# Final store issued from the Activation queue, with a handshake semaphore ahead of the closing clear

A Trainium2 kernel in Tile, reviewed for correctness before it was run.

## The reference

~~~python
import numpy as np
def setup_inputs():
    batch, seq, dim = 32, 512, 1024
    return {
        "x": np.random.randn(batch, seq, dim).astype(np.float32),
    }
def reference(x: np.ndarray) -> np.ndarray:
    relu_x = np.maximum(x, 0)
    return np.sum(relu_x, axis=-1).astype(np.float32)
import numpy as _np_drawn
_drawn = setup_inputs
def setup_inputs():
    _np_drawn.random.seed(223192317)
    return _drawn()
~~~

## The kernel before

This version passed the check below.

~~~python
import concourse.bass as bass
import concourse.tile as tile
from concourse import mybir
F32 = mybir.dt.float32
RELU = mybir.ActivationFunctionType.Relu
MAX, ADD = mybir.AluOpType.max, mybir.AluOpType.add
P = 128
ROWS = 16
NBUF = 3
TWO = [[16], [16], [8, 8], [8, 8], [8, 8], [7, 7], []]
ACT = [0, 0, 0, 0, 0, 2, 8]
DVE = [0, 0, 0, 0, 0, 0, 8]
TAIL = [8, 4]
HEAD, MIDDLE = 254, 518
LAST_DVE, LAST_ACT = 252, 151
MIDDLE_ACT, END_ACT = 214, 321
EARLY = 1
def kernel_body(tc: tile.TileContext, x: bass.AP, out: bass.AP):
    nc = tc.nc
    sems = Semaphores(tc)
    tc.close()
    tc.compile()
    nc.cur_bb = nc.bb_map[tc.start_bb_name]
    body = nc.cur_bb.bb.instructions
    ends = list(body)
    body.clear()
    n_stores = relu_sum(nc, sems, x, out)
    body.extend(ends)
    nc.cur_bb = nc.bb_map[tc.start_bb_name + "_end"]
    nc.cur_bb.bb.instructions.clear()
    nums = sorted(s.num for s in (*sems.loads, sems.act, sems.dve))
    cleared = range(nums[0], nums[-1] + 1)
    assert len(cleared) == len(nums)
    nc.sync.sem_clear(cleared)
    nc.sync.wait_ge(sems.stored, 16 * n_stores).then_inc(sems.stored, -16 * n_stores)
    open_without_barrier(tc, EARLY)
class Semaphores:
    def __init__(self, tc: tile.TileContext):
        n = len(TWO) + len(TAIL) + 4
        self.loads = [tc.alloc_semaphore(f"load{i}") for i in range(n)]
        self.act = tc.alloc_semaphore("act")
        self.dve = tc.alloc_semaphore("dve")
        self.end = self.loads[-1]
        self.stored = tc.alloc_semaphore("stored")
def relu_sum(nc, sems: Semaphores, x: bass.AP, out: bass.AP):
    x_flat = x.flatten_outer_dims()
    N, D = x_flat.shape
    NT = N // P
    NB = len(TWO)
    assert N == P * NT == P * ROWS * (NB + 1)
    assert sum(TAIL) == ROWS - 4
    assert HEAD + MIDDLE + LAST_DVE == D and HEAD == 2 + LAST_DVE
    bufs = [nc.alloc_sbuf_tensor(f"io{i}", [P, ROWS, D], F32) for i in range(NBUF)]
    res = nc.alloc_sbuf_tensor("res", [P, NT], F32)
    n_last = LAST_DVE + LAST_ACT
    last = nc.alloc_sbuf_tensor("last", [P, 2 + n_last + 2], F32)
    N1 = P * ROWS
    xf = x_flat[:N1].rearrange("(p m) d -> p m d", p=P)
    xv = x_flat[N1:].rearrange("(p m) d -> p m d", p=P)
    o_flat = out.rearrange("b s -> (b s)")
    of = o_flat[:N1].rearrange("(p m) -> p m", p=P)
    ov = o_flat[N1:].rearrange("(p m) -> p m", p=P)
    def rows(m, n):
        if m < ROWS:
            return xf[:, m : m + n, :]
        return xv[:, m - ROWS : m - ROWS + n, :]
    def sums(m, n):
        if m < ROWS:
            return of[:, m : m + n], res[:, m : m + n]
        return ov[:, m - ROWS : m - ROWS + n], res[:, m : m + n]
    n_load = n_act = n_dve = n_store = 0
    def load(dst, src, after=None):
        nonlocal n_load
        dma = nc.sync.dma_start(out=dst, in_=src)
        if after:
            dma.wait_op(sems.dve, after[1], "sem-ge")
        dma.then_inc(sems.loads[n_load], 16)
        n_load += 1
        return sems.loads[n_load - 1]
    def store(m, n, act, sem, count):
        nonlocal n_store
        dst, src = sums(m, n)
        if act:
            nc.sync.wait_ge(sems.act, act)
        nc.sync.dma_start(out=dst, in_=src).wait_op(sem, count, "sem-ge").then_inc(
            sems.stored, 16
        )
        n_store += 1
    def act_part(ap, accum_out, after):
        nc.scalar.activation(out=ap, in_=ap, func=RELU, accum_out=accum_out).wait_op(
            *after, "sem-ge"
        ).then_inc(sems.end, 1)
    def dve_part(ap, accum_out, after):
        i = nc.vector.tensor_scalar(
            out=ap,
            in0=ap,
            scalar1=0.0,
            scalar2=None,
            op0=MAX,
            op1=ADD,
            accum_out=accum_out,
        )
        if after is not None:
            i.wait_op(*after, "sem-ge")
        i.then_inc(sems.end, 1)
    def clamp(ap, loaded):
        nonlocal n_act
        if n_act == 0:
            nc.scalar.preload_act_table(RELU).wait_op(loaded, 16, "sem-ge")
            loaded = None
        i = nc.scalar.activation(out=ap, in_=ap, func=RELU)
        if loaded is not None:
            i.wait_op(loaded, 16, "sem-ge")
        i.then_inc(sems.act, 1)
        n_act += 1
    def total(ap, m, n):
        nonlocal n_dve
        nc.vector.tensor_reduce(
            out=res[:, m : m + n], in_=ap, axis=mybir.AxisListType.X, op=ADD
        ).wait_op(sems.act, n_act, "sem-ge").then_inc(sems.dve, 1)
        n_dve += 1
    def act_row(ap, accum_out, loaded):
        nonlocal n_act
        i = nc.scalar.activation(out=ap, in_=ap, func=RELU, accum_out=accum_out)
        if loaded is not None:
            i.wait_op(loaded, 16, "sem-ge")
        i.then_inc(sems.act, 1)
        n_act += 1
    def dve_row(ap, accum_out, loaded):
        nonlocal n_dve
        i = nc.vector.tensor_scalar(
            out=ap,
            in0=ap,
            scalar1=0.0,
            scalar2=None,
            op0=MAX,
            op1=ADD,
            accum_out=accum_out,
        )
        if loaded is not None:
            i.wait_op(loaded, 16, "sem-ge")
        i.then_inc(sems.dve, 1)
        n_dve += 1
    freed = []
    m = 0
    for j in range(NB):
        buf = bufs[j % NBUF]
        loaded = load(buf[:, :, :], rows(m, ROWS), j >= NBUF and freed[j - NBUF])
        c = 0
        act_waits = dve_waits = loaded
        for n in TWO[j]:
            clamp(buf[:, c : c + n, :], act_waits)
            total(buf[:, c : c + n, :], m + c, n)
            act_waits = None
            c += n
        for _ in range(ACT[j]):
            act_row(buf[:, c, :], res[:, m + c : m + c + 1], act_waits)
            act_waits = None
            c += 1
        for _ in range(DVE[j]):
            dve_row(buf[:, c, :], res[:, m + c : m + c + 1], dve_waits)
            dve_waits = None
            c += 1
        assert c == ROWS
        freed.append((n_act, n_dve))
        m += ROWS
    buf = bufs[NB % NBUF]
    c = 0
    for n in TAIL:
        loaded = load(
            buf[:, c : c + n, :], rows(m, n), None if c else freed[NB - NBUF]
        )
        for i in range(n):
            if i % 2 == 0 or (n == 8 and i == 7):
                act_row(buf[:, c, :], res[:, m : m + 1], loaded if i == 0 else None)
            else:
                dve_row(buf[:, c, :], res[:, m : m + 1], loaded if i == 1 else None)
            c += 1
            m += 1
    flat = buf[:, :, :].rearrange("p c d -> p (c d)")
    src = rows(m, 4).rearrange("p c d -> p (c d)")
    at = c * D
    head = 2 * D + HEAD
    middle = head + MIDDLE
    end = middle + n_last
    loaded = load(flat[:, at : at + head], src[:, :head])
    act_row(buf[:, c, :], res[:, m : m + 1], loaded)
    sums_act = n_act
    dve_row(buf[:, c + 1, :], res[:, m + 1 : m + 2], loaded)
    sums_dve = n_dve
    clamped = flat[:, at + 2 * D : at + head]
    nc.gpsimd.tensor_scalar(
        out=clamped, in0=clamped, scalar1=0.0, scalar2=None, op0=MAX
    ).wait_op(loaded, 16, "sem-ge").then_inc(sems.end, 1)
    for lo, hi, n, first, second in (
        (end, 4 * D, END_ACT, 2 + n_last, 3 + n_last),
        (head, middle, MIDDLE_ACT, 0, 1),
    ):
        loaded = load(flat[:, at + lo : at + hi], src[:, lo:hi])
        act_part(flat[:, at + lo : at + lo + n], last[:, first : first + 1], (loaded, 16))
        dve_part(flat[:, at + lo + n : at + hi], last[:, second : second + 1], (loaded, 16))
    loaded = load(last[:, 2 : 2 + n_last], src[:, middle:end])
    assert loaded is sems.end
    store(0, ROWS, freed[0][0], sems.dve, freed[0][1])
    store(ROWS, NT - ROWS - 2, sums_act, sems.dve, sums_dve)
    all_there = (sems.end, 16 + 5)
    nc.vector.scalar_tensor_tensor(
        out=clamped,
        in0=last[:, : 2 + LAST_DVE],
        scalar=0.0,
        in1=clamped,
        op0=MAX,
        op1=ADD,
        accum_out=res[:, NT - 2 : NT - 1],
    ).wait_op(*all_there, "sem-ge").then_inc(sems.end, 1)
    act_part(last[:, 2 + LAST_DVE :], res[:, NT - 1 : NT], all_there)
    store(NT - 2, 2, 0, sems.end, 16 + 5 + 2)
    return n_store
def open_without_barrier(tc: tile.TileContext, n_loads: int):
    SP = mybir.EngineType.SP
    blocks = tc.nc.main_func.blocks
    opening = blocks[0].instructions
    body = next(b for b in blocks if b.name == tc.start_bb_name).instructions
    for i in list(opening):
        if isinstance(i, (mybir.InstDrain, mybir.InstEventSemaphore)):
            opening.remove(i)
    loads = [i for i in body if i.engine == SP][:n_loads]
    for i in loads:
        assert isinstance(i, mybir.InstDMACopy)
        body.remove(i)
    at = next(n for n, i in enumerate(opening) if i.engine == SP)
    opening[at:at] = loads
_INS = ['x']
_OUTS = [((32, 512), 'float32')]
def kernel(**inputs):
    import numpy as _np
    import concourse.bacc as _bacc
    import concourse.tile as _tile
    from concourse import mybir as _mybir
    from concourse.bass_utils import run_bass_kernel_spmd as _run
    nc = _bacc.Bacc("TRN2", target_bir_lowering=False, num_devices=1)
    arrays, args = {}, []
    for name in _INS:
        a = _np.ascontiguousarray(inputs[name])
        if a.dtype.kind in "iu":
            a = a.astype(_np.int64)
        arrays[f"in_{name}_dram"] = a
        args.append(nc.dram_tensor(f"in_{name}_dram", a.shape, _mybir.dt.from_np(a.dtype), kind="ExternalInput").ap())
    for i, (shape, dtype) in enumerate(_OUTS):
        dt = _mybir.dt.from_np(_np.dtype(dtype))
        args.append(nc.dram_tensor(f"out_{i}_dram", shape, dt, kind="ExternalOutput").ap())
    with _tile.TileContext(nc) as tc:
        kernel_body(tc, *args)
    r = _run(nc, [arrays], core_ids=[0])
    got = tuple(r.results[0][f"out_{i}_dram"] for i in range(len(_OUTS)))
    return got[0]
~~~

## The change

The last two columns of sums are stored by a DMA issued from ScalarE, the engine that produces one of them, instead of from SP. SP used to be held by that store before it cleared the semaphores, so a new semaphore `issued` now tells SP that ScalarE has passed its wait on `sems.end`. SP takes `issued` back to zero, clears the load, `act` and `dve` semaphores, and waits for all three stores on `stored` as before. The aim is a shorter tail after the last sums are ready.

~~~diff
--- before.py
+++ after.py
@@ -41,8 +41,9 @@
         self.act = tc.alloc_semaphore("act")
         self.dve = tc.alloc_semaphore("dve")
         self.end = self.loads[-1]
         self.stored = tc.alloc_semaphore("stored")
+        self.issued = tc.alloc_semaphore("issued")
 def relu_sum(nc, sems: Semaphores, x: bass.AP, out: bass.AP):
     x_flat = x.flatten_outer_dims()
     N, D = x_flat.shape
     NT = N // P
@@ -213,10 +214,15 @@
         op1=ADD,
         accum_out=res[:, NT - 2 : NT - 1],
     ).wait_op(*all_there, "sem-ge").then_inc(sems.end, 1)
     act_part(last[:, 2 + LAST_DVE :], res[:, NT - 1 : NT], all_there)
-    store(NT - 2, 2, 0, sems.end, 16 + 5 + 2)
-    return n_store
+    dst, src = sums(NT - 2, 2)
+    nc.scalar.dma_start(out=dst, in_=src).wait_op(
+        sems.end, 16 + 5 + 2, "sem-ge"
+    ).then_inc(sems.stored, 16)
+    nc.scalar.sem_inc(sems.issued, 1)
+    nc.sync.wait_ge(sems.issued, 1).then_inc(sems.issued, -1)
+    return n_store + 1
 def open_without_barrier(tc: tile.TileContext, n_loads: int):
     SP = mybir.EngineType.SP
     blocks = tc.nc.main_func.blocks
     opening = blocks[0].instructions
~~~

## The check

The check is the build for the chip, then a run in the instruction-level simulator with its race detector on. The run must end, and the outputs must be finite and agree with the reference within bounds. The ways it can end:

A. it passes
B. a data race: two accesses to the same memory (SBUF, PSUM or DRAM) that nothing orders, a PSUM bank conflict among them
C. a semaphore race: a wait that different increments can meet, or an increment or clear that is not ordered with a wait and can change what the wait sees
D. deadlock or hang: instructions wait on each other for ever, whether the build finds the cycle, the simulator stops, or the run times out
E. NaN or inf turns up in an output or on the way
F. wrong values: finite, but they differ from the reference by more than the check allows
G. a read of memory that was never written or still holds another tile's data, or an access out of bounds
H. the build refuses the kernel: no space, an operand or instruction that the hardware rules do not allow, or a check of the builder such as low-precision accumulation
I. the chip stops the program with an error

## The review, before the run

**Clear of `sems.end` against the new wait on it (highest risk).** `sems.end` is `loads[-1]`, so `nc.sync.sem_clear(cleared)` zeroes it. In the old version SP itself waited for `sems.end >= 23` in its last store. Now ScalarE waits, and a clear that came too early would leave it waiting for ever.

The order is now ScalarE `dma_start(...).wait_op(sems.end, 23)`, then `nc.scalar.sem_inc(sems.issued, 1)`, then SP `wait_ge(sems.issued, 1)`, then `sem_clear`. A DMA's semaphore wait is held by the issuing sequencer before dispatch, as the Trainium skill page "DMA: Bandwidth & Descriptors" states. The `sem_inc` behind it therefore cannot run until 23 has been seen. The old version relied on the same property on SP, where a store's wait preceded the clear, and it passed.

`sem_inc` does not signal that the DMA is complete, and it need not. It only has to show that the wait has been passed. Completion is counted on `stored`.

**Count on `end`.**
- The last load gives 16, GpSimd 1, the two `act_part` calls 2 and the two `dve_part` calls 2, which makes 21.
- The final `scalar_tensor_tensor` and `act_part` wait for 21 and add 2, which makes 23.
- No subset of the increments reaches 23, so both columns of `res` are written when the store starts. ScalarE's own accumulator write is covered by its increment, not by program order alone.

**Other waits on cleared semaphores.** GpSimd's wait, the DVE waits and the ScalarE waits on loads, `act`, `dve` and `end` all precede increments that are part of the 23. SP inherits that order through `issued`. SP's own waits come earlier in its program.

**`stored`.** `store` now runs twice, and `return n_store + 1` gives 3. The final wait is for 48, with 2 × 16 from SP's DMAs and 16 from ScalarE's. Partial completions across two queues cannot make 48 without all three stores being complete. The decrement of 48 returns it to zero.

**`issued`.** There is one increment of 1, one wait for 1 and one decrement of 1 in the same SP instruction. It ends at zero and is rightly left out of the clear. It is allocated after `stored`, so `loads`, `act` and `dve` stay contiguous and `assert len(cleared) == len(nums)` holds.

**Deadlock.** SP issues all loads and both remaining stores before it waits for `issued`. ScalarE needs nothing from SP after the loads. There is no cycle.

**Data.** `sums(NT - 2, 2)` gives `res[:, 126:128]` and `ov[:, 110:112]`, the same slices as before. The second SP store covers columns 16 to 125, so neither SBUF nor DRAM ranges overlap. The dtype is F32 on both sides, so nothing is cast and a hardware queue may carry it.

**Opening block.** `open_without_barrier` strips event-semaphore instructions only from `blocks[0]`. The new ones are in the body block, so they survive. The first SP instruction in the body is still the first load, so the assertion on `InstDMACopy` holds.

**End block.** The `issued` wait is in the body, before SP's closing instructions from `ends`. `sem_clear` is in the following block, so program order on SP is kept.

**Numerics and uninitialised reads.** No arithmetic or buffer write changed.

**Least trust.** The `sem_inc` and `issued` handshake carries the whole ordering between two engines. It depends on the builder accepting a bare `sem_inc` on ScalarE and on the detector ordering it after the preceding DMA's wait. Both are consistent with how the old SP sequence was treated.

Chances: A 85%, B 2%, C 5%, D 2%, E 0.5%, F 0.5%, G 0.5%, H 4%, I 0.5%.

Forecast: A.

## The result

The version passed the check. It also gave the right result on a Trainium2 chip.

## An earlier try

An earlier version of this change failed with a semaphore race:

~~~text
SemaphoreRace: SP (I-163) clears semaphore 109:load9 from 16 to 0 and is not ordered after Pool (I-148)'s wait for it >= 16, which this update can make false again: on hardware the wait may pass before that, after it, or never.
~~~

From that version to this one:

~~~diff
--- before.py
+++ after.py
@@ -42,6 +42,7 @@
         self.dve = tc.alloc_semaphore("dve")
         self.end = self.loads[-1]
         self.stored = tc.alloc_semaphore("stored")
+        self.issued = tc.alloc_semaphore("issued")
 def relu_sum(nc, sems: Semaphores, x: bass.AP, out: bass.AP):
     x_flat = x.flatten_outer_dims()
     N, D = x_flat.shape
@@ -77,12 +78,12 @@
         dma.then_inc(sems.loads[n_load], 16)
         n_load += 1
         return sems.loads[n_load - 1]
-    def store(m, n, act, sem, count, queue=nc.sync):
+    def store(m, n, act, sem, count):
         nonlocal n_store
         dst, src = sums(m, n)
         if act:
             nc.sync.wait_ge(sems.act, act)
-        queue.dma_start(out=dst, in_=src).wait_op(sem, count, "sem-ge").then_inc(
+        nc.sync.dma_start(out=dst, in_=src).wait_op(sem, count, "sem-ge").then_inc(
             sems.stored, 16
         )
         n_store += 1
@@ -214,8 +215,13 @@
         accum_out=res[:, NT - 2 : NT - 1],
     ).wait_op(*all_there, "sem-ge").then_inc(sems.end, 1)
     act_part(last[:, 2 + LAST_DVE :], res[:, NT - 1 : NT], all_there)
-    store(NT - 2, 2, 0, sems.end, 16 + 5 + 2, nc.scalar)
-    return n_store
+    dst, src = sums(NT - 2, 2)
+    nc.scalar.dma_start(out=dst, in_=src).wait_op(
+        sems.end, 16 + 5 + 2, "sem-ge"
+    ).then_inc(sems.stored, 16)
+    nc.scalar.sem_inc(sems.issued, 1)
+    nc.sync.wait_ge(sems.issued, 1).then_inc(sems.issued, -1)
+    return n_store + 1
 def open_without_barrier(tc: tile.TileContext, n_loads: int):
     SP = mybir.EngineType.SP
     blocks = tc.nc.main_func.blocks
~~~

## Which parts matter

Each of these was run through the same check:

- the change without its part at lines 217 to 218 (from `store(NT - 2, 2, 0, sems.end, 16 + 5 + 2)`) of the kernel before: passed the check

## Why

**The clear against the waits of other engines.** `nc.sync.sem_clear(cleared)` zeroes every load semaphore, `act` and `dve`. It is safe only if every wait on them has already passed.

In the kernel before, SP's last store carried the wait for `sems.end` at 16 + 5 + 2, so SP reached the clear only after that count. Moving the store to `nc.scalar` takes that wait off SP. The chain that replaces it is:
- ScalarE's DMA waits for 23.
- `nc.scalar.sem_inc(sems.issued, 1)` follows it on the same engine.
- `nc.sync.wait_ge(sems.issued, 1)` holds SP.
- SP then reaches the clear.

**Why 23 covers GpSimd.** The total on `end` is 16 from its load, 1 from GpSimd, 2 from ScalarE, 2 from VectorE, and 2 from the closing pair. All of them are needed to reach 23. GpSimd's one instruction waits for its load and then does `.then_inc(sems.end, 1)`, so 23 implies that its wait has passed.

**What the earlier try decides.** That version issued the same store from ScalarE, with the same count on `stored`, but without `issued`. It failed on SP's clear of `load9` against Pool's wait for 16. Seven block loads and two `TAIL` loads take `load0` to `load8`. `load9` is therefore the head load, the one on which GpSimd waits.

ScalarE's and VectorE's waits on `load9` were still covered. SP's second store waits for `sums_act` and `sums_dve`, which count their rows of that load. GpSimd reports only to `end`, and SP no longer waited on `end`. The final wait on `stored` could not help, because it stands after the clear.

Apart from the handshake, the step to this version only writes out the store inline. The handshake is therefore what removed the race.

**Why a bare `sem_inc` is enough.** It does not show that the store's data has landed, and it need not. It shows that ScalarE has got past the DMA's wait. The Trainium skill, "DMA: Bandwidth & Descriptors", says that such a wait is made on the issuing sequencer before dispatch. Completion is counted separately on `stored`.

**Counts on `stored` and `issued`.** `store` runs twice and `return n_store + 1` gives 3, so SP waits for 48 and subtracts 48. With a plain `return n_store`, SP would wait for 32 while three stores give 48; it could end early and leave a remainder (not run). `issued` gains 1 and loses 1 in SP's wait, so it needs no place in the clear.

**The contiguous range.** `issued` is allocated after `stored`, so `assert len(cleared) == len(nums)` still holds. If allocation is consecutive, placing it between `act` and `dve` would break that assertion (not run).

**Data.** `sums(NT - 2, 2)` is the slice that the old store used: `res[:, 126:128]`. SP's stores cover columns 0 to 125. The wait for 23 includes the increments of both instructions that write the last two columns.

**What the evidence does not settle.** The run without the part at lines 217 to 218 leaves the old SP store and an unused `issued`. It shows that the allocation alone is harmless, and nothing about the handshake. The tool named one race; whether later loads or `end` would also have been reported in the earlier try is not run. Leaving out only the decrement of `issued` is not run. No timing is shown, so a shorter tail is not shown either.

## On a chip

The version also gave the right result on a Trainium2 chip, but one right run does not prove an ordering, since the earlier try's message says such a wait may pass before the clear, after it, or never. That the ScalarE increment cannot overtake the DMA's wait rests on the Trainium skill page "DMA: Bandwidth & Descriptors" and on the detector's acceptance.

## The review in hindsight

The forecast was right. The deciding step was to put the clear first and follow the order to it: "SP inherits that order through `issued`", together with the count that no subset of increments reaches 23. The line "GpSimd's wait, the DVE waits and the ScalarE waits on loads, `act`, `dve` and `end` all precede increments that are part of the 23" covers the very wait on which the earlier try failed.

One weakness is real but did not change the result. The review centred the danger on ScalarE's wait on `end` and handled GpSimd's wait in one sentence. GpSimd is the engine with no path to SP except `end`. Setting that beside `store(ROWS, NT - ROWS - 2, sums_act, sems.dve, sums_dve)`, which covers the other two engines up to the head load, would have shown one place where an order such as the handshake's is needed.

## What to carry to other kernels

When a wait moves from one engine to another, list what the old engine did after it, above all a semaphore clear, and find a new order for every wait on each cleared semaphore. Look first for the engine that reports through only one semaphore; here GpSimd reported only through `end`, and without the handshake its wait on `load9` raced with the clear. An increment placed behind a DMA on its issuing engine can show that the DMA's wait has passed, but it does not by itself show the data's arrival; here that is counted on the DMA's own semaphore, `stored`.
